# Tail of the expert phase: last block's down projection moved to the transpose banks, its evacuation divided between ScalarE and VectorE

A Trainium2 kernel in raw Bass, reviewed for correctness before it was run.

## The reference

~~~python
import math
import jax
import jax.numpy as jnp
from jax import lax
import numpy as np
D_MODEL = 1024
BATCH = 1
SEQ = 1024
DEPTH = 1
DEC_BATCH = 8
DEC_SEQ = 8
PAST_LEN = 1024
PAGE_SIZE = 128
N_HEADS = 16
HEAD_DIM = 64
N_KV_HEADS = 4
GQA_GROUP = N_HEADS // N_KV_HEADS
WINDOW = 128
ATTN_BLOCK = WINDOW
Q_DIM = N_HEADS * HEAD_DIM
KV_DIM = N_KV_HEADS * HEAD_DIM
N_BUCKETS = 32
MAX_EXACT = N_BUCKETS // 2
MAX_DISTANCE = 128
D_CONV = D_MODEL
CONV_WIDTH = 31
N_GROUPS = 4
EXPERTS_PER_GROUP = 8
N_EXPERTS = N_GROUPS * EXPERTS_PER_GROUP
TOP_K = 2
D_EXPERT = 256
MOE_BLOCK = 128
EPS = 1e-6
IN_DIM = 2 * D_CONV + Q_DIM + 2 * KV_DIM + 2 * D_MODEL
SPLITS = [D_CONV, 2 * D_CONV, 2 * D_CONV + Q_DIM, 2 * D_CONV + Q_DIM + KV_DIM,
          2 * D_CONV + Q_DIM + 2 * KV_DIM, 2 * D_CONV + Q_DIM + 2 * KV_DIM + D_MODEL]
kernel_name = "hybrid_conformer_swa_hmoe_step"
def rmsnorm(x, g):
    xf = x.astype(jnp.float32)
    y = xf * lax.rsqrt(jnp.mean(xf * xf, axis=-1, keepdims=True) + EPS)
    return (y * g.astype(jnp.float32)).astype(x.dtype)
def layernorm(x, g, b):
    xf = x.astype(jnp.float32)
    xc = xf - jnp.mean(xf, axis=-1, keepdims=True)
    var = jnp.mean(xc * xc, axis=-1, keepdims=True)
    y = xc * lax.rsqrt(var + EPS) * g.astype(jnp.float32) + b.astype(jnp.float32)
    return y.astype(x.dtype)
def t5_bucket(dist):
    n = jnp.maximum(dist, 0)
    nf = jnp.maximum(n, 1).astype(jnp.float32)
    large = MAX_EXACT + (jnp.log(nf / MAX_EXACT) / math.log(MAX_DISTANCE / MAX_EXACT)
                         * (N_BUCKETS - MAX_EXACT)).astype(jnp.int32)
    return jnp.where(n < MAX_EXACT, n, jnp.minimum(large, N_BUCKETS - 1))
def project(xn, w_in, q_norm_g, k_norm_g):
    lead = xn.shape[:-1]
    h = xn @ w_in
    a, b, q, k, v, ga, gb = jnp.split(h, SPLITS, axis=-1)
    glu = a * jax.nn.sigmoid(b)
    q = rmsnorm(q.reshape(lead + (N_KV_HEADS, GQA_GROUP, HEAD_DIM)), q_norm_g)
    k = rmsnorm(k.reshape(lead + (N_KV_HEADS, HEAD_DIM)), k_norm_g)
    v = v.reshape(lead + (N_KV_HEADS, HEAD_DIM))
    return glu, q, k, v, ga, gb
def conv_branch(glu_hist, w_dw, b_dw, conv_ln_g, conv_ln_b, w_conv_out, b_conv_out):
    y = lax.conv_general_dilated(glu_hist, w_dw[:, None, :], window_strides=(1,), padding='VALID',
                                 dimension_numbers=('NWC', 'WIO', 'NWC'),
                                 feature_group_count=D_CONV) + b_dw
    y = jax.nn.silu(layernorm(y, conv_ln_g, conv_ln_b))
    return y @ w_conv_out + b_conv_out
def window_attention(q, k, v, q_pos, k_pos, rel_bias, attn_sinks):
    s = jnp.einsum('...qkgd,...skd->...qskg', q, k).astype(jnp.float32) * (HEAD_DIM ** -0.5)
    dist = q_pos[..., :, None] - k_pos[..., None, :]
    valid = (dist >= 0) & (dist < WINDOW) & (k_pos[..., None, :] >= 0)
    bias = rel_bias.reshape(N_BUCKETS, N_KV_HEADS, GQA_GROUP)[t5_bucket(dist)].astype(jnp.float32)
    s = jnp.where(valid[..., None, None], s + bias, -jnp.inf)
    sink = jnp.broadcast_to(attn_sinks.reshape(N_KV_HEADS, GQA_GROUP).astype(jnp.float32),
                            s.shape[:-3] + (1,) + s.shape[-2:])
    p = jax.nn.softmax(jnp.concatenate([s, sink], axis=-3), axis=-3)[..., :-1, :, :]
    return jnp.einsum('...qskg,...skd->...qkgd', p.astype(v.dtype), v)
def hier_moe(xn, w_grp, b_grp, w_router, b_router, w_gate, w_up, w_down):
    t = xn.shape[0]
    g_logits = (xn @ w_grp).astype(jnp.float32) + b_grp.astype(jnp.float32)
    grp = jnp.argmax(g_logits, axis=-1)
    p_grp = jnp.take_along_axis(jax.nn.softmax(g_logits, axis=-1), grp[:, None], axis=-1)
    e_logits = ((xn @ w_router).astype(jnp.float32) + b_router.astype(jnp.float32)).reshape(
        t, N_GROUPS, EXPERTS_PER_GROUP)
    e_logits = jnp.take_along_axis(e_logits, grp[:, None, None], axis=1)[:, 0]
    top_p, top_i = lax.top_k(jax.nn.softmax(e_logits, axis=-1), TOP_K)
    weights = p_grp * top_p / jnp.sum(top_p, axis=-1, keepdims=True)
    eid = grp[:, None].astype(jnp.int32) * EXPERTS_PER_GROUP + top_i.astype(jnp.int32)
    n_pairs = t * TOP_K
    e_flat = eid.reshape(n_pairs)
    order = jnp.argsort(e_flat).astype(jnp.int32)
    e_sorted = e_flat[order]
    counts = jnp.bincount(e_flat, length=N_EXPERTS).astype(jnp.int32)
    starts = jnp.cumsum(counts) - counts
    pcounts = (counts + MOE_BLOCK - 1) // MOE_BLOCK * MOE_BLOCK
    pends = jnp.cumsum(pcounts)
    pstarts = pends - pcounts
    dest = pstarts[e_sorted] + jnp.arange(n_pairs, dtype=jnp.int32) - starts[e_sorted]
    n_blocks = -(-(n_pairs + N_EXPERTS * (MOE_BLOCK - 1)) // MOE_BLOCK)
    rows = n_blocks * MOE_BLOCK
    tok_buf = jnp.zeros((rows,), jnp.int32).at[dest].set(order // TOP_K)
    w_buf = jnp.zeros((rows,), jnp.float32).at[dest].set(weights.reshape(n_pairs)[order])
    blk_start = jnp.arange(n_blocks, dtype=jnp.int32) * MOE_BLOCK
    blk_expert = jnp.minimum(jnp.sum(blk_start[:, None] >= pends[None, :], axis=1), N_EXPERTS - 1)
    xb = xn[tok_buf].reshape(n_blocks, MOE_BLOCK, D_MODEL)
    def expert_block(args):
        xblk, e = args
        hid = jax.nn.silu(xblk @ w_gate[e]) * (xblk @ w_up[e])
        return hid @ w_down[e]
    yb = lax.map(expert_block, (xb, blk_expert)).reshape(rows, D_MODEL)
    return jnp.zeros_like(xn).at[tok_buf].add(yb * w_buf[:, None].astype(yb.dtype))
def finish_layer(x, conv_out, attn_o, ga, gb, w_attn_out, w_out, norm_ffn_g,
                 w_grp, b_grp, w_router, b_router, w_gate, w_up, w_down):
    bsz, t = x.shape[0], x.shape[1]
    attn_out = attn_o.reshape(bsz, t, Q_DIM) @ w_attn_out
    merged = jax.nn.sigmoid(ga) * conv_out + jax.nn.sigmoid(gb) * attn_out
    h = x + merged @ w_out
    hn = rmsnorm(h, norm_ffn_g).reshape(bsz * t, D_MODEL)
    return h + hier_moe(hn, w_grp, b_grp, w_router, b_router, w_gate, w_up, w_down).reshape(bsz, t, D_MODEL)
def setup_inputs(seed: int = 0) -> dict:
    key = jax.random.key(seed)
    ks = jax.random.split(key, 28)
    def nrm(k, shape, scale):
        return jax.random.normal(k, shape, jnp.float32) * scale
    return {
        "x_prompt": nrm(ks[0], (BATCH, SEQ, D_MODEL), 1.0),
        "x_sample": nrm(ks[1], (DEC_BATCH, DEC_SEQ, D_MODEL), 1.0),
        "state_conv": nrm(ks[2], (DEC_BATCH, CONV_WIDTH - 1, D_CONV), 0.5),
        "cache_k": nrm(ks[3], (DEC_BATCH, WINDOW, N_KV_HEADS, HEAD_DIM), 1.0),
        "cache_v": nrm(ks[4], (DEC_BATCH, WINDOW, N_KV_HEADS, HEAD_DIM), 1.0),
        "norm_attn_g": 1.0 + nrm(ks[5], (D_MODEL,), 0.05),
        "w_in": nrm(ks[6], (D_MODEL, IN_DIM), D_MODEL ** -0.5),
        "q_norm_g": 1.0 + nrm(ks[7], (HEAD_DIM,), 0.05),
        "k_norm_g": 1.0 + nrm(ks[8], (HEAD_DIM,), 0.05),
        "rel_bias": nrm(ks[9], (N_BUCKETS, N_HEADS), 0.5),
        "attn_sinks": nrm(ks[10], (N_HEADS,), 0.5),
        "w_dw": nrm(ks[11], (CONV_WIDTH, D_CONV), CONV_WIDTH ** -0.5),
        "b_dw": nrm(ks[12], (D_CONV,), 0.02),
        "conv_ln_g": 1.0 + nrm(ks[13], (D_CONV,), 0.05),
        "conv_ln_b": nrm(ks[14], (D_CONV,), 0.02),
        "w_conv_out": nrm(ks[15], (D_CONV, D_MODEL), D_CONV ** -0.5),
        "b_conv_out": nrm(ks[16], (D_MODEL,), 0.02),
        "w_attn_out": nrm(ks[17], (Q_DIM, D_MODEL), Q_DIM ** -0.5),
        "w_out": nrm(ks[18], (D_MODEL, D_MODEL), D_MODEL ** -0.5),
        "norm_ffn_g": 1.0 + nrm(ks[19], (D_MODEL,), 0.05),
        "w_grp": nrm(ks[20], (D_MODEL, N_GROUPS), D_MODEL ** -0.5),
        "b_grp": nrm(ks[21], (N_GROUPS,), 0.01),
        "w_router": nrm(ks[22], (D_MODEL, N_EXPERTS), D_MODEL ** -0.5),
        "b_router": nrm(ks[23], (N_EXPERTS,), 0.01),
        "w_gate": nrm(ks[24], (N_EXPERTS, D_MODEL, D_EXPERT), D_MODEL ** -0.5),
        "w_up": nrm(ks[25], (N_EXPERTS, D_MODEL, D_EXPERT), D_MODEL ** -0.5),
        "w_down": nrm(ks[26], (N_EXPERTS, D_EXPERT, D_MODEL), D_EXPERT ** -0.5),
    }
def reference(x_prompt, x_sample, state_conv, cache_k, cache_v, norm_attn_g, w_in, q_norm_g, k_norm_g,
              rel_bias, attn_sinks, w_dw, b_dw, conv_ln_g, conv_ln_b, w_conv_out, b_conv_out,
              w_attn_out, w_out, norm_ffn_g, w_grp, b_grp, w_router, b_router, w_gate, w_up, w_down):
    y_prompt = x_prompt
    y_sample = x_sample
    for _layer in range(DEPTH):
        bsz, t = y_prompt.shape[0], y_prompt.shape[1]
        xn = rmsnorm(y_prompt, norm_attn_g)
        glu, q, k, v, ga, gb = project(xn, w_in, q_norm_g, k_norm_g)
        glu_hist = jnp.concatenate([jnp.zeros((bsz, CONV_WIDTH - 1, D_CONV), glu.dtype), glu], axis=1)
        conv_out = conv_branch(glu_hist, w_dw, b_dw, conv_ln_g, conv_ln_b, w_conv_out, b_conv_out)
        nblk = t // ATTN_BLOCK
        qb = q.reshape(bsz, nblk, ATTN_BLOCK, N_KV_HEADS, GQA_GROUP, HEAD_DIM)
        kb = k.reshape(bsz, nblk, ATTN_BLOCK, N_KV_HEADS, HEAD_DIM)
        vb = v.reshape(bsz, nblk, ATTN_BLOCK, N_KV_HEADS, HEAD_DIM)
        k_band = jnp.concatenate([jnp.concatenate([jnp.zeros_like(kb[:, :1]), kb[:, :-1]], axis=1), kb], axis=2)
        v_band = jnp.concatenate([jnp.concatenate([jnp.zeros_like(vb[:, :1]), vb[:, :-1]], axis=1), vb], axis=2)
        q_pos = jnp.arange(t, dtype=jnp.int32).reshape(nblk, ATTN_BLOCK)
        k_pos = jnp.concatenate([q_pos - ATTN_BLOCK, q_pos], axis=-1)
        o = window_attention(qb, k_band, v_band, q_pos, k_pos, rel_bias, attn_sinks)
        o = o.reshape(bsz, t, N_KV_HEADS, GQA_GROUP, HEAD_DIM)
        y_prompt = finish_layer(y_prompt, conv_out, o, ga, gb, w_attn_out, w_out, norm_ffn_g,
                                w_grp, b_grp, w_router, b_router, w_gate, w_up, w_down)
        state_conv_prompt = glu_hist[:, -(CONV_WIDTH - 1):]
        cache_k_prompt = k[:, -WINDOW:]
        cache_v_prompt = v[:, -WINDOW:]
        xn = rmsnorm(y_sample, norm_attn_g)
        glu, q, k, v, ga, gb = project(xn, w_in, q_norm_g, k_norm_g)
        glu_hist = jnp.concatenate([state_conv.astype(glu.dtype), glu], axis=1)
        conv_out = conv_branch(glu_hist, w_dw, b_dw, conv_ln_g, conv_ln_b, w_conv_out, b_conv_out)
        k_all = jnp.concatenate([cache_k.astype(k.dtype), k], axis=1)
        v_all = jnp.concatenate([cache_v.astype(v.dtype), v], axis=1)
        q_pos = PAST_LEN + jnp.arange(y_sample.shape[1], dtype=jnp.int32)
        k_pos = jnp.concatenate([PAST_LEN - WINDOW + jnp.arange(WINDOW, dtype=jnp.int32), q_pos])
        o = window_attention(q, k_all, v_all, q_pos, k_pos, rel_bias, attn_sinks)
        y_sample = finish_layer(y_sample, conv_out, o, ga, gb, w_attn_out, w_out, norm_ffn_g,
                                w_grp, b_grp, w_router, b_router, w_gate, w_up, w_down)
        state_conv_sample = glu_hist[:, -(CONV_WIDTH - 1):]
        cache_k_sample = k_all[:, -WINDOW:]
        cache_v_sample = v_all[:, -WINDOW:]
    return (y_prompt, y_sample, state_conv_prompt, cache_k_prompt, cache_v_prompt,
            state_conv_sample, cache_k_sample, cache_v_sample)
_drawn_inputs = setup_inputs
def setup_inputs(seed=0):
    import zlib
    import numpy as np
    out = dict(_drawn_inputs(seed))
    spreads = {}
    factors = {'q_norm_g': 2.931,
     'attn_sinks': 7.774,
     'conv_ln_b': 3.376,
     'b_grp': 23.667,
     'b_router': 2.704}
    for name, (base, spread) in spreads.items():
        noise = np.random.default_rng([zlib.crc32(name.encode()), seed]).standard_normal(out[name].shape)
        drawn = base * np.exp(spread * noise) if base else spread * noise
        out[name] = jnp.asarray(drawn.astype(out[name].dtype))
    for name, factor in factors.items():
        out[name] = (out[name] * factor).astype(out[name].dtype)
    return out
~~~

## The kernel before

This version passed the check below.

Parts that the change does not touch are left out, as marked.

~~~python
from contextlib import ExitStack
import numpy as np
import concourse.bass as bass
from concourse import mybir
F32 = mybir.dt.float32
F16 = mybir.dt.float16
I32 = mybir.dt.int32
U32 = mybir.dt.uint32
ALU = mybir.AluOpType
ACT = mybir.ActivationFunctionType
AX = mybir.AxisListType
ds = bass.ds
P = 128
D = 1024
KC = D // P
SEQ = 1024
NSEQ, DSEQ = 8, 8
T = SEQ + NSEQ * DSEQ
NT = SEQ // P
TT = NT + 1
TP = TT * P
THIRD = 364
TM = 3 * THIRD
TS = NSEQ * DSEQ
HS = TS // 2
SU = 8
HD, NH, NKV = 64, 16, 4
GQ = NH // NKV
KVW = NKV * HD
QKVW = D + 2 * KVW
WIN = 128
SW = WIN + HS
NB = 32
RW = 383
COPIES = 32
TAPS = 31
HIST = TAPS - 1
SLEN = HIST + DSEQ
GLU_W = HIST + SEQ + NSEQ * SLEN
COL_A, COL_B, COL_Q, COL_GA, COL_GB = 0, D, 2 * D, 2 * D + QKVW, 3 * D + QKVW
IN_DIM = 4 * D + QKVW
NG, EPG = 4, 8
NE = NG * EPG
DE = 256
BLK = 128
NOV = 16
NBLK = NE + 2 * NOV
NCOL = (T + BLK - 1) // BLK * NE + 1
RP = 8 + NE
LANES, LANE_BITS = 4, 5
EPS = 1e-6
NEG = -1.0e30
S_X, S_W, S_H = 64.0, 128.0, 32.0
UNSCALE = 1.0 / (S_X * S_W)
S_LOGIT = S_X * S_X * 8.0
class OnChip:
    pass
def mm3(pe, out, stat, mov, start, stop):
    pe.matmul(out, stat[0], mov[0], start=start, stop=False)
    pe.matmul(out, stat[0], mov[1], start=False, stop=False)
# ... lines 61 to 67 left out
def attention_phase(nc, sem, g, A):
    with ExitStack() as c:
        def sb(name, shape, dt):
            return c.enter_context(nc.sbuf_tensor(name, shape, dt))
        def ps(name, shape, dt):
            return c.enter_context(nc.psum_tensor(name, shape, dt))
# ... lines 74 to 254 left out
        def _(act):
# ... lines 256 to 263 left out
            def x_turned(t):
                act.wait_ge(xT_done, t + 1)
                act.activation(g.xnT_h[:, :, t * P:(t + 1) * P], psT[:], ACT.Copy, scale=S_X).then_inc(x_high, 1)
            def early_piece(t, nb):
                act.wait_ge(proj_done, 3 * t + nb + 1)
# ... lines 269 to 279 left out
            def turned(dst, use):
                act.wait_ge(T_done, use + 1)
                act.activation(dst, psT[:], ACT.Copy, scale=S_X).then_inc(T_high, 1)
            def split_qkv(t):
                act.wait_ge(T_done, use_q(t) + 1)
                act.activation(qT_h[:], psT[:], ACT.Copy, scale=gq64[:, 0:1]).then_inc(T_high, 1)
                act.wait_ge(kT_done, t + 1)
                act.wait_ge(o_done, 4 * t)
# ... lines 288 to 332 left out
            def turned_p(t, grp, first):
# ... lines 334 to 336 left out
                act.wait_ge(T_done, use_p(t, grp) + 1)
                act.activation(pT_h[:, grp % 2, 0:n], psT[:, 0:n], ACT.Copy, scale=S_X).then_inc(T_high, 1)
            def cut_feature(n):
                act.wait_ge(feat_ld[n], 16)
# ... lines 341 to 372 left out
        def _(dve):
# ... lines 374 to 392 left out
            def norms(t):
# ... lines 394 to 404 left out
                dve.tensor_scalar(k2[:], slot(kn, t).rearrange("p (h d) -> p h d", d=HD).unsqueeze(2)
                                  .to_broadcast([P, NKV, 2, HD]), 1.0, None, ALU.mult).then_inc(k2_done, 1)
            def low_turned(dst, high, use):
                dve.wait_ge(T_high, use + 1)
# ... lines 409 to 420 left out
            def logits(t, grp, lo):
# ... lines 422 to 429 left out
                dve.wait_ge(s_free, 4 * n + 4)
                dve.tensor_scalar(ntop[:, s], top[:, s], -1.0, None, ALU.mult).then_inc(ntop_done, 1)
                dve.tensor_tensor(sk[:, s], sink[:, grp * GQ:(grp + 1) * GQ], top[:, s],
                                  ALU.subtract).then_inc(sk_done, 1)
# ... lines 434 to 475 left out
            dve.wait_ge(gk_ld, 16)
            dve.tensor_scalar(gq64[:], gq[:], S_X, None, ALU.mult).then_inc(setup_done, 1)
            dve.wait_ge(snk_ld, 32)
            x_scale(7)
# ... lines 480 to 735 left out
def conv_phase(nc, sem, g, A):
    with ExitStack() as c:
        def sb(name, shape, dt):
            return c.enter_context(nc.sbuf_tensor(name, shape, dt))
        W32 = 3
        NP = 5 * KC + 2
# ... lines 742 to 757 left out
        NC = (TM + P - 1) // P
# ... lines 759 to 761 left out
        psa = c.enter_context(nc.psum_tensor("c_psa", [P, 3, 512], F32))
        psm = c.enter_context(nc.psum_tensor("c_psm", [P, 2, 512], F32))
# ... lines 764 to 835 left out
        NTAP = TAPS - 1
# ... lines 837 to 1122 left out
        def _(dve):
# ... lines 1124 to 1126 left out
            dve.sem_inc(w_low, W32 + 1)
            dve.tensor_scalar(g.s_nsink[:], g.s_nsink[:], -1.0, None, ALU.mult).then_inc(s_sink, 1)
            def low(n, pos):
                dve.wait_ge(w_high, n + 1)
# ... lines 1131 to 1167 left out
            def sample_softmax():
# ... lines 1169 to 1186 left out
                dve.wait_ge(vec_ld, 16)
                dve.tensor_scalar(halves[:], vecs[:, 1:3], 0.5, None, ALU.mult).then_inc(setup, 1)
            def sample_denominators():
                dve.wait_ge(s_exp, SU + 1)
# ... lines 1191 to 1295 left out
            dve.wait_ge(setup, 5)
            dve.tensor_scalar(token_var[:, 0:NC - 1], psb_var[:, 0:NC - 1], EPS, None, ALU.add).then_inc(v_done, 1)
            dve.tensor_scalar(token_var[0:TM - SEQ, NC - 1:NC], psb_var[0:TM - SEQ, NC - 1:NC], EPS, None,
                              ALU.add).then_inc(v_done, 1)
# ... lines 1300 to 1363 left out
        def _(pe):
# ... lines 1365 to 1527 left out
            def merged(j, s):
# ... lines 1529 to 1534 left out
                if n > 3:
                    pe.wait_ge(m_out, n - 3)
                cols = slice(s * THIRD, (s + 1) * THIRD)
                for k in range(KC):
                    if n == 0:
                        pe.wait_ge(lo_done, k + 1)
                    last = mm3(pe, m_banks[n % 4], (w_h[:, pos, k], w_l[pos][:, k]),
                               (g.caT_h[:, k, cols], g.caT_l[:, k, cols]), k == 0, k == KC - 1)
                last.then_inc(m_mm, 1)
            for j in range(KC):
# ... lines 1545 to 1548 left out
def ffn_phase(nc, sem, g, A):
    with ExitStack() as c:
        def sb(name, shape, dt):
            return c.enter_context(nc.sbuf_tensor(name, shape, dt))
        def ps(name, shape, dt):
            return c.enter_context(nc.psum_tensor(name, shape, dt))
        GU = 2 * DE
        HK = KC // 2
        W_GU, W_DN = KC * GU, 2 * D
# ... lines 1558 to 1571 left out
        hT = xnT_f[:, rest + 2 * D + 3 * DE:rest + 2 * D + 4 * DE].bitcast(F16).rearrange("p (a k n) -> p a k n", a=2, k=2)
        hT_h, hT_l = hT[:, 0], hT[:, 1]
        lastT_h, lastT_l = (big_f[:, rest:rest + 2 * D].bitcast(F16).rearrange("p (b a k n) -> p b a k n", b=2, a=2, k=KC)[:, a, 0, 0:2]
                            for a in range(2))
        xT = big_f[:, rest:rest + 2 * D].bitcast(F16).rearrange("p (b a k n) -> p b a k n", b=2, a=2, k=KC)
# ... lines 1577 to 1583 left out
        hn = sb("o_hn", [P, 2, D], F32)
        y_o = hn
        room = sb("o_room", [P, W_GU + W_DN], F32)
        gu32.append(room[:, 0:W_GU].rearrange("p (k n) -> p k n", k=KC))
# ... lines 1588 to 1629 left out
        table = sb("r_table", [P, NE], U32)
        part = sb("r_part", [P, NE], F32)
        in_slot = xnT_f[:, rest + 2 * D + 2 * DE:rest + 2 * D + 4 * DE].bitcast(F16).rearrange("p (k t n) -> p k t n", k=2, t=4)
        at_expert = upper[:].bitcast(F16).rearrange("p (k t n) -> p k t n", k=2, t=4)
        ctl = sb("r_ctl", [1, NBLK + NOV + 1], I32)
        r_h_f, r_l_f = (buf[:].rearrange("p k n -> p (k n)").bitcast(F32) for buf in (r_h, r_l))
        cnt = r_h_f[0:1, 0:5 * NE].rearrange("p (a n) -> p a n", a=5)
        cnt_i = r_l_f[0:1, 0:NE + 2].bitcast(I32)
        late = r_l_f[0:1, 2 * NE:2 * NE + 4 * NOV].rearrange("p (a n) -> p a n", a=4)
        cmp = hnT_f[0:1, 0:NOV * NE].rearrange("p (b n) -> p b n", b=NOV)
        psH = ps("o_psH", [P, 2, D], F32)
        psT = ps("o_psT", [P, KC, P], F32)
        psM = ps("o_psM", [P, 512], F32)
        psN = ps("o_psN", [P, 512], F32)
        psR = psM[:, 0:TT * NE].rearrange("p (t n) -> p t n", n=NE)
        psC = psH[:, 1, 0:NE]
        psS = psM[:, TT * NE:(TT + 1) * NE]
        psL = psN[:, 2 * P:2 * P + RP]
        psG = [bank[:, 0:DE].rearrange("p (j n) -> p j n", j=2) for bank in (psH[:, 0, 0:512], psH[:, 0, 512:D])]
        psU = [bank[:, 0:DE].rearrange("p (j n) -> p j n", j=2) for bank in (psM, psN)]
        psY = psH[:, 1]
        r_ld, rb_ld, gain_ld, iota_ld, upper_ld, unused_st = (
            sem("o_" + n) for n in ("r_ld", "rb_ld", "gain_ld", "iota_ld", "upper_ld", "unused_st"))
        x_ld = (sem("o_x_ld0"), sem("o_x_ld1"), sem("o_x_ld2"))
        mm, h_done, sum_done, mean_done, rstd_done, hn_done, hn_st, h_st = (
            sem("o_" + n) for n in ("mm", "h", "sum", "mean", "rstd", "hn", "hn_st", "h_st"))
        T_done, T_high, T_low, l_mm, l_done, r_cut = (
            sem("o_" + n) for n in ("T", "T_high", "T_low", "l_mm", "l", "r_cut"))
        picked_done = sem("r_picked")
        in_slot_done, table_mm, table_done = sem("r_in_slot"), sem("r_table_mm"), sem("r_table_done")
        step, gexp, gexp_out, eexp, eexp_out, both_done, rank_mm, slots_done, toks, scat, ctl_done = (
            sem("r_" + n) for n in ("step", "gexp", "gexp_out", "eexp", "eexp_out", "both", "rank_mm", "slots", "toks",
                                    "scat", "ctl"))
        pairs_ld, late_ld, xg_zero, all_out = sem("e_pairs_ld"), sem("e_late_ld"), sem("e_xg_zero"), sem("e_all_out")
        gather_go, scatter_go = sem("e_gather_go"), sem("e_scatter_go")
        gu_ld = tuple((sem("e_gu_ld0" + n), sem("e_gu_ld1" + n)) for n in "abcdx")
        d_ld = tuple(sem("e_d_ld" + n) for n in "abcdx")
        xg_ld = (sem("e_xg_ld0"), sem("e_xg_ld1"))
        y_st = (sem("e_y_st0"), sem("e_y_st1"))
        gu_high, gu_low = (sem("e_gu_high0"), sem("e_gu_high1")), (sem("e_gu_low0"), sem("e_gu_low1"))
        d_high, d_low = sem("e_d_high"), sem("e_d_low")
        xT_done, xT_high, xT_low, g_mm, gu_mm, sg_done, hid_done = (
            sem("e_" + n) for n in ("xT", "xT_high", "xT_low", "g_mm", "gu_mm", "sg", "hid"))
        hT_high, hT_low, y_mm, y_out = (sem("e_" + n) for n in ("hT_high", "hT_low", "y_mm", "y_out"))
        idx_done, idx_y_done = sem("e_idx"), sem("e_idx_y")
        block = c.enter_context(nc.Block())
        halves = (slice(0, HK), slice(HK, KC))
        ROUNDS = 5
        STATIC = 4 * ROUNDS + 8
        BATCHES = ((0, 4), (4, 7), (7, TT))
        PICKS = (1, 2, 4)
        MARKS = (1, 3, 6)
# ... lines 1682 to 1690 left out
        def token(b):
            return pairs.bitcast(U32)[:, ds(b, 1), 0]
        def weight(b):
            return pairs[:, ds(b, 1), 1]
        def rounds(eng):
            eng.wait_ge(ctl_done, 1)
            return eng.value_load(ctl[0:1, NBLK + NOV:NBLK + NOV + 1], min_val=6, max_val=6 + NOV // 2)
        @block.sync
        def _(sp):
# ... lines 1700 to 1721 left out
            def late_column(i):
                col = sp.value_load(ctl[0:1, NBLK + i:NBLK + i + 1], min_val=0, max_val=NCOL - 1)
                sp.dma_start(pairs[:, NE + 2 * i + 1], by_column[ds(col, 1)].rearrange("n p a -> (n p) a")).then_inc(late_ld, 16)
            load_x(0)
            sp.dma_start(r32, A["w_rt"]).then_inc(r_ld, 16)
# ... lines 1727 to 1748 left out
            load_expert(4, 2, 0)
            sp.dma_start(pairs[:, NE:].rearrange("p b a -> p (b a)"), A["c_unused"][:, 0:4 * NOV]).then_inc(late_ld, 16)
            load_up(5, 3, 0)
            load_up(5, 3, 1)
# ... lines 1753 to 1756 left out
            load_down(5, 3)
            few = rounds(sp)
            sp.wait_ge(l_mm, TT)
            load_down(6, 4)
            sp.wait_ge(scat, 16 * 2 * TT)
            sp.wait_ge(late_ld, 16)
            for i in range(0, 6):
                late_column(i)
# ... lines 1765 to 1774 left out
            load_down(7, 0, 3)
            for i in range(13, NOV):
                late_column(i)
            for b in range(9, STATIC):
# ... lines 1779 to 1787 left out
            def load_down_any(b, f):
                e = sp.value_load(ctl[0:1, ds(b, 1)], min_val=0, max_val=NE - 1)
                sp.wait_ge(d_low, b - 3)
                sp.dma_start(d32[f].rearrange("p k n -> p (k n)"),
                             A["w_dn"][ds(e, 1)].rearrange("a p n -> (a p) n")).then_inc(d_ld[f], 16)
            with sp.Fori(ROUNDS, few) as v:
                for q in range(4):
                    load_up_any(4 * v + 8 + q, q + 1)
                    load_down_any(4 * v + 7 + q, q)
            load_down_any(4 * few + 7, 0)
            sp.wait_ge(y_st[0], 32 * few + 64)
            sp.sem_inc(all_out, 1)
            sp.wait_ge(y_st[1], 32 * few + 64)
            sp.sem_inc(all_out, 1)
        @block.gpsimd
        def _(pool):
# ... lines 1804 to 1811 left out
            def scatter_pairs(n):
                pool.wait_ge(slots_done, n + 1)
                for t in range(*BATCHES[n]):
                    rows = P if t < NT else TS
                    for k in range(2):
                        pool.indirect_dma_start(out=A["pair_dram"],
                                                out_offset=bass.IndirectOffsetOnAxis(ap=dest[0:rows, k, t:t + 1], axis=0),
                                                in_=pair[0:rows, k, t, :], in_offset=None).then_inc(scat, 16)
            def gather_static(b):
                if b > 1:
                    pool.wait_ge(xT_done, b - 1)
                pool.indirect_dma_start(out=xg[:, b % 2], out_offset=None, in_=A["hn_dram"],
                                        in_offset=bass.IndirectOffsetOnAxis(ap=table[:, b:b + 1], axis=0),
                                        bounds_check=T - 1, oob_is_err=False).then_inc(xg_ld[b % 2], 16)
            def scatter_static(b):
                pool.wait_ge(y_out, b + 1)
                pool.indirect_dma_start(out=A["y_all"],
                                        out_offset=bass.IndirectOffsetOnAxis(ap=table[:, b:b + 1], axis=0),
                                        in_=y_o[:, b % 2], in_offset=None, compute_op=ALU.add,
                                        bounds_check=T - 1, oob_is_err=False).then_inc(y_st[b % 2], 16)
            def gather(b, p, u):
                pool.wait_ge(xg_ld[p], 16 * u)
                pool.tensor_copy(idx[:, p:p + 1], token(b)).then_inc(idx_done, 1)
                pool.wait_ge(idx_done, b - 7)
                pool.wait_ge(xT_done, b - 1)
                pool.sem_inc(gather_go, 1)
                pool.indirect_dma_start(out=xg[:, p], out_offset=None, in_=A["hn_dram"],
                                        in_offset=bass.IndirectOffsetOnAxis(ap=idx[:, p:p + 1], axis=0),
                                        bounds_check=T - 1, oob_is_err=False).then_inc(xg_ld[p], 16)
            def scatter(b, p, u):
                pool.wait_ge(y_st[p], 16 * u)
                pool.tensor_copy(idx_y[:, p:p + 1], token(b)).then_inc(idx_y_done, 1)
                pool.wait_ge(idx_y_done, b - 2)
                pool.wait_ge(y_out, b + 1)
                pool.sem_inc(scatter_go, 1)
                pool.indirect_dma_start(out=A["y_all"],
                                        out_offset=bass.IndirectOffsetOnAxis(ap=idx_y[:, p:p + 1], axis=0),
                                        in_=y_o[:, p], in_offset=None, compute_op=ALU.add,
                                        bounds_check=T - 1, oob_is_err=False).then_inc(y_st[p], 16)
            pool.iota(pair[:].bitcast(U32)[:, :, :, 0], [[0, 2], [P, TT]], base=0, channel_multiplier=1).then_inc(toks, 1)
            pool.wait_ge(toks, 1)
            pool.wait_ge(unused_st, 16)
            for t in range(TT):
                root(t)
                store_hn(t)
                if t == 6:
                    scatter_pairs(0)
            scatter_pairs(1)
            pool.wait_ge(hn_st, 16 * TT)
            pool.wait_ge(xg_zero, 1)
            pool.wait_ge(table_done, 3)
            gather_static(0)
            gather_static(1)
            scatter_pairs(2)
            pool.wait_ge(h_st, 16 * TT)
            for b in range(2, 6):
                gather_static(b)
            scatter_static(0)
            gather_static(6)
            scatter_static(1)
            gather_static(7)
            scatter_static(2)
            few = rounds(pool)
            pool.wait_ge(pairs_ld, 16)
            pool.wait_ge(late_ld, 16 * NOV + 16)
            with pool.Fori(0, few) as v:
                for q in range(4):
                    gather(4 * v + 8 + q, q % 2, 2 * v + 4 + q // 2)
                    scatter(4 * v + 3 + q, (q + 1) % 2, 2 * v + (q + 3) // 2)
            for q in range(5):
                scatter(4 * few + 3 + q, (q + 1) % 2, 2 * few + (q + 3) // 2)
        @block.scalar
        def _(act):
            def turned(t):
                act.wait_ge(T_done, t + 1)
                act.wait_ge(l_mm, t)
                act.activation(hnT_h, psT[:], ACT.Copy, scale=S_X).then_inc(T_high, 1)
            def squares(t):
                act.wait_ge(h_done, t + 1)
                act.wait_ge(mean_done, t)
                if t > 1:
                    act.wait_ge(hn_st, 16 * (t - 1))
                act.activation(hn[:, t % 2], x_in[:, t % 3], ACT.Square, accum_out=ss[:]).then_inc(sum_done, 1)
            def exps(n):
                a, b = BATCHES[n]
                act.wait_ge(gexp, PICKS[n])
                act.activation(gex[:, a:b], gex[:, a:b], ACT.Exp).then_inc(gexp_out, 1)
                act.wait_ge(eexp, PICKS[n])
                act.activation(ratio[:, a:b], ratio[:, a:b], ACT.Exp).then_inc(eexp_out, 1)
# ... lines 1901 to 1909 left out
            def rows(b, p):
                act.wait_ge(xT_done, b + 1)
                act.activation(xT_h[:, p], psT[:], ACT.Copy, scale=S_X).then_inc(xT_high, 1)
            def gate(b, p):
                act.wait_ge(g_mm, b + 1)
                act.wait_ge(hid_done, b)
                act.activation(sg, psG[p], ACT.Silu, scale=UNSCALE).then_inc(sg_done, 1)
            def hidden(b):
                act.wait_ge(hid_done, b + 1)
                act.wait_ge(y_mm, b)
                act.activation(hT_h, hid, ACT.Copy, scale=UNSCALE * S_H).then_inc(hT_high, 1)
            def last_hidden(b):
                act.wait_ge(hid_done, b + 1)
                act.wait_ge(gu_mm, b)
                act.activation(lastT_h, hid, ACT.Copy, scale=UNSCALE * S_H).then_inc(hT_high, 1)
            def result(b, p, u, first=False):
                act.wait_ge(y_mm, b + 1)
                if not first:
                    act.wait_ge(y_st[p], 16 * u)
                act.activation(y_o[:, p], psY, ACT.Copy, scale=weight(b)).then_inc(y_out, 1)
            def body(b, p, up, down, u, first=False):
                gate(b, p)
                act.wait_ge(gu_mm, b + 1)
                cut(up, p, 0)
                if not first or p:
                    result(b - 1, 1 - p, u if p else u - 1, first)
                rows(b + 2, p)
                hidden(b)
                cut(up, p, 1)
                if not first or p:
                    cut_down(down, 1 - p)
            act.wait_ge(r_ld, 16)
            act.activation(r_h[:], r32, ACT.Copy, scale=S_W).then_inc(r_cut, 1)
# ... lines 1943 to 1966 left out
            act.wait_ge(scat, 16 * 2 * TT)
            act.dma_start(pairs[:, 0:NE], A["pair_dram"].rearrange("(p n) a -> p n a", p=P)[:, 0:NE]).then_inc(pairs_ld, 16)
            body(0, 0, staged(2), staged(1), 0, True)
            act.wait_ge(pairs_ld, 16)
            body(1, 1, staged(3), staged(2), 0, True)
            for b in range(2, STATIC - 2):
                body(b, b % 2, staged(b + 2), staged(b + 1), b // 2)
            few = rounds(act)
            with act.Fori(ROUNDS, few) as v:
                for q in range(4):
                    body(4 * v + 6 + q, q % 2, staged_up(q, v), staged_down(q, v), 2 * v + 3 + q // 2)
            b, u = 4 * few + 6, 2 * few + 3
            gate(b, 0)
            result(b - 1, 1, u - 1)
            hidden(b)
            cut_down(staged_down(0, few), 1)
            gate(b + 1, 1)
            last_hidden(b + 1)
            result(b, 0, u)
            result(b + 1, 1, u)
        @block.vector
        def _(dve):
            steps = []
            def done(ins):
                steps.append(1)
                ins.then_inc(step, 1)
                dve.wait_ge(step, len(steps))
            def residual(t):
                dve.wait_ge(mm, t + 1)
                dve.wait_ge(x_ld[t % 3], 16 * (t // 3 + 1))
                dve.scalar_tensor_tensor(x_in[:, t % 3], psH[:, t % 2], UNSCALE, x_in[:, t % 3], op0=ALU.mult,
                                         op1=ALU.add).then_inc(h_done, 1)
            def mean(t):
                dve.wait_ge(sum_done, t + 1)
                dve.tensor_scalar(ms[:], ss[:], 1.0 / D, EPS, ALU.mult, ALU.add).then_inc(mean_done, 1)
            def normed(t):
                dve.wait_ge(rstd_done, t + 1)
                dve.scalar_tensor_tensor(hn[:, t % 2], x_in[:, t % 3], rstd[:, 0:1], gain, op0=ALU.mult,
                                         op1=ALU.mult).then_inc(hn_done, 1)
            def turned(t):
                dve.wait_ge(T_high, t + 1)
                dve.scalar_tensor_tensor(hnT_l, psT[:], S_X, hnT_h, op0=ALU.mult, op1=ALU.subtract).then_inc(T_low, 1)
            def logits(t):
                dve.wait_ge(l_mm, t + 1)
# ... lines 2011 to 2067 left out
            def tokens(n):
                dve.wait_ge(table_mm, n + 1)
                if n == 0:
                    dve.tensor_scalar(part[:], psS, float(T), None, ALU.add).then_inc(table_done, 1)
                else:
                    dve.wait_ge(table_done, n)
                    dve.tensor_tensor(part[:] if n == 1 else table[:], psS, part[:], ALU.add).then_inc(table_done, 1)
            def shares(n):
                a, b = BATCHES[n]
# ... lines 2077 to 2082 left out
                dve.wait_ge(toks, 1)
                dve.tensor_scalar(pair[:, 0, a:b, 1], den[:, 2, a:b], 1.0 / (S_H * S_W), None, ALU.mult)
                done(dve.scalar_tensor_tensor(pair[:, 1, a:b, 1], den[:, 2, a:b], 1.0 / (S_H * S_W), ratio[:, a:b],
                                              op0=ALU.mult, op1=ALU.mult))
# ... lines 2087 to 2127 left out
            def control_blocks():
                which = iota[0:1, 0:NOV]
                done(dve.tensor_tensor(cmp, iota[0:1, 0:NE].unsqueeze(1).to_broadcast([1, NOV, NE]),
                                       late[:, 0].unsqueeze(2).to_broadcast([1, NOV, NE]), ALU.is_equal))
                done(dve.tensor_tensor(cmp, cmp, cnt[:, 2].unsqueeze(1).to_broadcast([1, NOV, NE]), ALU.mult))
                done(dve.tensor_reduce(late[:, 1], cmp, AX.X, ALU.add))
                done(dve.tensor_tensor(late[:, 1], which, late[:, 1], ALU.subtract))
                done(dve.scalar_tensor_tensor(late[:, 1], late[:, 1], float(NE), late[:, 0], op0=ALU.mult, op1=ALU.add))
                done(dve.tensor_scalar(late[:, 1], late[:, 1], float(NE), float(NCOL - 1), ALU.add, ALU.min))
                done(dve.tensor_scalar(late[:, 0], late[:, 0], float(NE - 1), None, ALU.min))
                dve.tensor_copy(ctl[:, 0:NE], iota[0:1, 0:NE])
                for spare in range(2):
                    dve.tensor_copy(ctl[:, NE:NBLK].rearrange("p (b a) -> p b a", a=2)[:, :, spare], late[:, 0])
                dve.tensor_copy(ctl[:, NBLK:NBLK + NOV], late[:, 1])
                done(dve.tensor_scalar(cnt_i[:, NE:NE + 1], cnt[:, 1, NE - 1:NE], 13.0, None, ALU.add))
                dve.tensor_scalar(ctl[:, NBLK + NOV:], cnt_i[:, NE:NE + 1], 1, None, ALU.arith_shift_right).then_inc(ctl_done, 1)
            def low(b, load, p, half):
                dve.wait_ge(gu_high[half], b + 1)
# ... lines 2146 to 2152 left out
            def rows(b, p):
                dve.wait_ge(xT_high, b + 1)
                dve.scalar_tensor_tensor(xT_l[:, p], psT[:], S_X, xT_h[:, p], op0=ALU.mult,
                                         op1=ALU.subtract).then_inc(xT_low, 1)
            def gate(b, p):
# ... lines 2158 to 2161 left out
            def hidden(b):
                dve.wait_ge(hT_high, b + 1)
                dve.scalar_tensor_tensor(hT_l, hid, UNSCALE * S_H, hT_h, op0=ALU.mult,
                                         op1=ALU.subtract).then_inc(hT_low, 1)
            def last_hidden(b):
                dve.wait_ge(hT_high, b + 1)
                dve.scalar_tensor_tensor(lastT_l, hid, UNSCALE * S_H, lastT_h, op0=ALU.mult,
                                         op1=ALU.subtract).then_inc(hT_low, 1)
            def body(b, p, up, down, first=False):
                gate(b, p)
                low(b + 2, up, p, 0)
# ... lines 2173 to 2175 left out
                if not first:
                    low_down(b + 1, down, 1 - p)
            dve.memset(one[:], 1.0)
            done(dve.memset(ones[:], 1.0))
# ... lines 2180 to 2187 left out
            done(dve.tensor_copy(below_T[:], pair[:].bitcast(U32)[:, 0, :, 0]))
            done(dve.tensor_scalar(below_T[:], below_T[:], -float(T), None, ALU.add))
            for t in range(TT):
                residual(t)
# ... lines 2192 to 2232 left out
            experts_of(2)
            slots(2)
            control_groups()
            rows(0, 0)
            control_blocks()
            rows(1, 1)
            for b in range(STATIC - 2):
                body(b, b % 2, staged(b + 2), staged(b + 1), b == 0)
            few = rounds(dve)
            with dve.Fori(ROUNDS, few) as v:
                for q in range(4):
                    body(4 * v + 6 + q, q % 2, staged_up(q, v), staged_down(q, v))
            b = 4 * few + 6
            gate(b, 0)
            hidden(b)
            low_down(b + 1, staged_down(0, few), 1)
            gate(b + 1, 1)
            last_hidden(b + 1)
        @block.tensor
        def _(pe):
            def quarter(t, i):
                cols = slice(i // 2 * 512, (i // 2 + 1) * 512)
                for k in range(i % 2 * HK, (i % 2 + 1) * HK):
                    last = mm3(pe, psH[:, t % 2, cols], (g.mT_h[:, k, t * P:(t + 1) * P], g.mT_l[:, k, t * P:(t + 1) * P]),
                               (wo_h[:, k, cols], wo_l[:, k, cols]), k == 0, k == KC - 1)
                if i == 3:
                    last.then_inc(mm, 1)
            def keep_warm(n):
                for i in range(n):
                    pe.matmul(psH[:, 1, 512:D], gu_h[:, 0, i % KC, 0:P], gu_h[:, 0, i % KC], start=True, stop=True)
            def turn_h(t):
                pe.wait_ge(hn_done, t + 1)
                pe.wait_ge(T_low, t)
                for k in range(KC):
                    last = pe.transpose(psT[:, k, :], hn[:, t % 2, k * P:(k + 1) * P], g.ident[:])
                last.then_inc(T_done, 1)
            def route(t):
                pe.wait_ge(T_low, t + 1)
                pe.wait_ge(l_done, t)
                for k in range(KC):
                    last = mm3(pe, psL, (hnT_h[:, k, :], hnT_l[:, k, :]), (r_h[:, k, :], r_l[:, k, :]), k == 0,
                               k == KC - 1)
                last.then_inc(l_mm, 1)
# ... lines 2276 to 2302 left out
            def turn(b, p, u):
                pe.wait_ge(xg_ld[p], 16 * u + 16)
                pe.wait_ge(xT_low, b)
                for k in range(KC):
                    last = pe.transpose(psT[:, k, :], xg[:, p, k * P:(k + 1) * P], g.ident[:])
                last.then_inc(xT_done, 1)
            def gate_up(b, p, first=False, part=range(4)):
                if part[0] == 0:
                    pe.wait_ge(gu_low[0], b + 1)
                    pe.wait_ge(gu_low[1], b + 1)
                    pe.wait_ge(xT_low, b + 1)
                    if not first:
                        pe.wait_ge(hid_done, b - 1)
                for j in part:
                    cols = slice(j * P, (j + 1) * P)
                    for k in range(KC):
                        last = mm3(pe, (psG, psU)[j // 2][p][:, j % 2], (gu_h[:, p, k, cols], gu_l[:, p, k, cols]),
                                   (xT_h[:, p, k, :], xT_l[:, p, k, :]), k == 0, k == KC - 1)
                    if j % 2:
                        last.then_inc((g_mm, gu_mm)[j // 2], 1)
            def down(b, p, part=(0, 1), hT_h=hT_h, hT_l=hT_l):
                if 0 in part:
                    pe.wait_ge(d_low, b + 1)
                    pe.wait_ge(hT_low, b + 1)
                    pe.wait_ge(y_out, b)
                for n in part:
                    cols = slice(n * 512, (n + 1) * 512)
                    for k in range(2):
                        last = mm3(pe, psY[:, cols], (hT_h[:, k, :], hT_l[:, k, :]),
                                   (d_h[:, p, k, cols], d_l[:, p, k, cols]), k == 0, k == 1)
                if 1 in part:
                    last.then_inc(y_mm, 1)
            for t in range(TT):
                if t > 1:
                    pe.wait_ge(h_done, t - 1)
                quarter(t, 0)
                if t == 1:
                    pe.wait_ge(r_cut, 2)
                if t > 1:
                    route(t - 2)
                if t == 6:
                    pe.wait_ge(step, 2)
                    ranks(0)
                if t == 7:
                    place(0)
                quarter(t, 1)
                quarter(t, 2)
# ... lines 2350 to 2372 left out
            gate_up(0, 0, True, range(2, 4))
            turn(2, 0, 1)
            gate_up(1, 1, True)
            down(0, 0)
            turn(3, 1, 1)
            few = rounds(pe)
            with pe.Fori(0, few + 1) as v:
                for i in range(2, 6):
                    b, p = 4 * v + i, i % 2
                    gate_up(b, p)
                    down(b - 1, 1 - p)
                    turn(b + 2, p, 2 * v + i // 2 + 1)
            b = 4 * few + 6
            gate_up(b, 0)
            down(b - 1, 1)
            gate_up(b + 1, 1)
            down(b, 0, (0,))
            down(b, 0, (1,))
            down(b + 1, 1, hT_h=lastT_h, hT_l=lastT_l)
def program(nc, arrays, debug=None):
    A = dict(arrays)
    A["dist_dram"] = nc.dram_tensor("dist_dram", [COPIES * NH, RW], F32).ap()
    A["gates"] = nc.dram_tensor("gates", [2 * KC, P, TM], F32).ap()
    A["hn_dram"] = nc.dram_tensor("hn_dram", [TP, D], F32).ap()
    A["pair_dram"] = nc.dram_tensor("pair_dram", [P * NCOL, 2], F32).ap()
    g = OnChip()
    with ExitStack() as c:
        def sb(name, shape, dt, ctx=c):
            return ctx.enter_context(nc.sbuf_tensor(name, shape, dt))
        held = []
        def sem(name):
            held.append(nc.alloc_semaphore(name=name))
            return held[-1]
        def phase_end():
            nc.clear_and_free_semaphores(list(held))
            held.clear()
            nc.all_engine_barrier()
# ... lines 2410 to 2419 left out
        with ExitStack() as c1:
# ... lines 2421 to 2426 left out
            g.psb = c1.enter_context(nc.psum_tensor("c_psb", [P, 3, 512], F32))
# ... lines 2428 to 2457 left out
def layout(x_prompt, x_sample, state_conv, cache_k, cache_v, norm_attn_g, w_in, q_norm_g, k_norm_g, rel_bias,
# ... lines 2459 to 2481 left out
    inside = (dist >= 0) & (dist < WIN)
    c_bucket = ((bucket[None, :] == np.arange(NB)[:, None]) & inside[None, :]).astype(f)
    c_mask = np.broadcast_to(np.where(inside, f(0), f(NEG * S_LOGIT)), (NH, RW))
    return {k: np.ascontiguousarray(v) for k, v in {
        "x_all": x_all, "norm_attn_g": norm_attn_g, "w_in": w_in, "gq2": np.concatenate([q_norm_g] * 2)[:, None],
        "k_norm_g": k_norm_g, "rel_bias": even_heads_first(rel_bias), "attn_sinks": even_heads_first(attn_sinks),
        "cache_k": cache_k.reshape(NSEQ, WIN, KVW), "cache_v": cache_v.reshape(NSEQ, WIN, KVW),
# ... lines 2489 to 2501 left out
OUTPUTS = {"y_all": (TP, D), "sc_prompt": (D, HIST), "ck_prompt": (WIN, KVW), "cv_prompt": (WIN, KVW),
           "sc_sample": (D, NSEQ, HIST), "ck_sample": (NSEQ, WIN, KVW), "cv_sample": (NSEQ, WIN, KVW)}
def kernel(**inputs):
# ... lines 2505 to 2508 left out
    aps = {n: nc.dram_tensor(n, a.shape, mybir.dt.from_np(a.dtype), kind="ExternalInput").ap()
           for n, a in arrays.items()}
    aps.update({n: nc.dram_tensor(n, s, F32, kind="ExternalOutput").ap() for n, s in OUTPUTS.items()})
# ... lines 2512 to 2520 left out
~~~

## The change

The last expert block's down projection no longer has to wait for the previous block's result to leave `psY`. It accumulates into `psLast`, a flat view of the two `psT` banks, which are idle once the last rows have been transposed. ScalarE then scales and evacuates columns 0:512 while VectorE does columns 512:D. Each half adds one to `y_out`, and the final scatter waits for both, which shortens the serial tail of the phase.

~~~diff
--- before.py
+++ after.py
@@ -1647,8 +1647,9 @@
         psL = psN[:, 2 * P:2 * P + RP]
         psG = [bank[:, 0:DE].rearrange("p (j n) -> p j n", j=2) for bank in (psH[:, 0, 0:512], psH[:, 0, 512:D])]
         psU = [bank[:, 0:DE].rearrange("p (j n) -> p j n", j=2) for bank in (psM, psN)]
         psY = psH[:, 1]
+        psLast = psT[:].rearrange("p k n -> p (k n)")
         r_ld, rb_ld, gain_ld, iota_ld, upper_ld, unused_st = (
             sem("o_" + n) for n in ("r_ld", "rb_ld", "gain_ld", "iota_ld", "upper_ld", "unused_st"))
         x_ld = (sem("o_x_ld0"), sem("o_x_ld1"), sem("o_x_ld2"))
         mm, h_done, sum_done, mean_done, rstd_done, hn_done, hn_st, h_st = (
@@ -1837,13 +1838,13 @@
                 pool.sem_inc(gather_go, 1)
                 pool.indirect_dma_start(out=xg[:, p], out_offset=None, in_=A["hn_dram"],
                                         in_offset=bass.IndirectOffsetOnAxis(ap=idx[:, p:p + 1], axis=0),
                                         bounds_check=T - 1, oob_is_err=False).then_inc(xg_ld[p], 16)
-            def scatter(b, p, u):
+            def scatter(b, p, u, parts=1):
                 pool.wait_ge(y_st[p], 16 * u)
                 pool.tensor_copy(idx_y[:, p:p + 1], token(b)).then_inc(idx_y_done, 1)
                 pool.wait_ge(idx_y_done, b - 2)
-                pool.wait_ge(y_out, b + 1)
+                pool.wait_ge(y_out, b + parts)
                 pool.sem_inc(scatter_go, 1)
                 pool.indirect_dma_start(out=A["y_all"],
                                         out_offset=bass.IndirectOffsetOnAxis(ap=idx_y[:, p:p + 1], axis=0),
                                         in_=y_o[:, p], in_offset=None, compute_op=ALU.add,
@@ -1878,9 +1879,9 @@
                 for q in range(4):
                     gather(4 * v + 8 + q, q % 2, 2 * v + 4 + q // 2)
                     scatter(4 * v + 3 + q, (q + 1) % 2, 2 * v + (q + 3) // 2)
             for q in range(5):
-                scatter(4 * few + 3 + q, (q + 1) % 2, 2 * few + (q + 3) // 2)
+                scatter(4 * few + 3 + q, (q + 1) % 2, 2 * few + (q + 3) // 2, 2 if q == 4 else 1)
         @block.scalar
         def _(act):
             def turned(t):
                 act.wait_ge(T_done, t + 1)
@@ -1982,9 +1983,11 @@
             cut_down(staged_down(0, few), 1)
             gate(b + 1, 1)
             last_hidden(b + 1)
             result(b, 0, u)
-            result(b + 1, 1, u)
+            act.wait_ge(y_mm, b + 2)
+            act.wait_ge(y_st[1], 16 * u)
+            act.activation(y_o[:, 1, 0:512], psLast[:, 0:512], ACT.Copy, scale=weight(b + 1)).then_inc(y_out, 1)
         @block.vector
         def _(dve):
             steps = []
             def done(ins):
@@ -2247,8 +2250,13 @@
             hidden(b)
             low_down(b + 1, staged_down(0, few), 1)
             gate(b + 1, 1)
             last_hidden(b + 1)
+            dve.wait_ge(y_mm, b + 2)
+            dve.wait_ge(y_st[1], 32 * few + 48)
+            dve.wait_ge(pairs_ld, 16)
+            dve.wait_ge(late_ld, 16 * NOV + 16)
+            dve.tensor_scalar(y_o[:, 1, 512:D], psLast[:, 512:D], weight(b + 1), None, ALU.mult).then_inc(y_out, 1)
         @block.tensor
         def _(pe):
             def quarter(t, i):
                 cols = slice(i // 2 * 512, (i // 2 + 1) * 512)
@@ -2319,17 +2327,18 @@
                         last = mm3(pe, (psG, psU)[j // 2][p][:, j % 2], (gu_h[:, p, k, cols], gu_l[:, p, k, cols]),
                                    (xT_h[:, p, k, :], xT_l[:, p, k, :]), k == 0, k == KC - 1)
                     if j % 2:
                         last.then_inc((g_mm, gu_mm)[j // 2], 1)
-            def down(b, p, part=(0, 1), hT_h=hT_h, hT_l=hT_l):
+            def down(b, p, part=(0, 1), hT_h=hT_h, hT_l=hT_l, out=psY):
                 if 0 in part:
                     pe.wait_ge(d_low, b + 1)
                     pe.wait_ge(hT_low, b + 1)
-                    pe.wait_ge(y_out, b)
+                    if out is psY:
+                        pe.wait_ge(y_out, b)
                 for n in part:
                     cols = slice(n * 512, (n + 1) * 512)
                     for k in range(2):
-                        last = mm3(pe, psY[:, cols], (hT_h[:, k, :], hT_l[:, k, :]),
+                        last = mm3(pe, out[:, cols], (hT_h[:, k, :], hT_l[:, k, :]),
                                    (d_h[:, p, k, cols], d_l[:, p, k, cols]), k == 0, k == 1)
                 if 1 in part:
                     last.then_inc(y_mm, 1)
             for t in range(TT):
@@ -2387,9 +2396,9 @@
             down(b - 1, 1)
             gate_up(b + 1, 1)
             down(b, 0, (0,))
             down(b, 0, (1,))
-            down(b + 1, 1, hT_h=lastT_h, hT_l=lastT_l)
+            down(b + 1, 1, hT_h=lastT_h, hT_l=lastT_l, out=psLast)
 def program(nc, arrays, debug=None):
     A = dict(arrays)
     A["dist_dram"] = nc.dram_tensor("dist_dram", [COPIES * NH, RW], F32).ap()
     A["gates"] = nc.dram_tensor("gates", [2 * KC, P, TM], F32).ap()
~~~

## The check

The check is the build for the chip, then a run in the instruction-level simulator with its race detector on. The run must end, and the outputs must be finite and agree with the reference within bounds. The ways it can end:

A. it passes
B. a data race: two accesses to the same memory (SBUF, PSUM or DRAM) that nothing orders, a PSUM bank conflict among them
C. a semaphore race: a wait that different increments can meet, or an increment or clear that is not ordered with a wait and can change what the wait sees
D. deadlock or hang: instructions wait on each other for ever, whether the build finds the cycle, the simulator stops, or the run times out
E. NaN or inf turns up in an output or on the way
F. wrong values: finite, but they differ from the reference by more than the check allows
G. a read of memory that was never written or still holds another tile's data, or an access out of bounds
H. the build refuses the kernel: no space, an operand or instruction that the hardware rules do not allow, or a check of the builder such as low-precision accumulation
I. the chip stops the program with an error

## The review, before the run

Let N = 4·few + 6 be the block named `b` in the tails. The last block is N + 1. With few = 6 these are 30 and 31.

**`psT` reuse: safe.** The last transposes are `turn(b + 2, p, …)` for block N + 1. ScalarE reads them in `rows`, and VectorE reads them after `xT_high`. `gate_up(b + 1, 1)` waits `xT_low` ≥ N + 2, so both reads have finished before `down(…, out=psLast)` is issued. Nothing writes `psT` afterwards.

**Banks: safe.** `psT` is 4 KiB per partition, two banks. Columns 0:512 and 512:D fall in separate banks, so the ScalarE and VectorE reads do not collide. Both wait `y_mm` ≥ N + 2, which follows the last matmul. Each column group starts with `start=True` in its own bank, so stale accumulate bits do not matter. `psY` is still guarded by `y_out` for every other block.

**`y_o[:, 1]` reuse: safe.** Both halves wait `y_st[1]` ≥ 32·few + 48. That is 2·few + 3 scatters of odd blocks, up to block N − 1.

**`pairs` on VectorE: safe.** It waits `pairs_ld` 16 and `late_ld` 16·NOV + 16 = 272, which is all 17 DMAs. The index reaches at most 4·14 + 7 = 63, inside NBLK = 64. The per-partition scalar is at a register offset, as ScalarE's `scale=weight(b)` already is. Some doubt remains about whether the builder takes that form on VectorE.

**Progress: safe.** VectorE's new waits follow `last_hidden(b + 1)`, which supplies the last `hT_low` that PE needs. The `y_st[1]` wait depends on the scatter of N − 1, which needs only ScalarE's earlier results.

**Totals: correct.** ScalarE's `result` calls for blocks 0..N give N + 1 increments, and the two halves bring `y_out` to N + 3. The last scatter waits `b + parts` = N + 1 + 2 = N + 3. The final `y_st` waits are unchanged and still match.

**The intermediate `y_out` wait: least trusted.** Before the change only ScalarE incremented `y_out`, in order, so `y_out` ≥ k + 1 meant that block k was in `y_o`. Now VectorE increments it too.

The scatter of block N waits `pool.wait_ge(y_out, b + parts)` with parts = 1, so ≥ N + 1. After `result` of N − 1 the count is N. The next increment should be ScalarE's `result(b, 0, u)`. VectorE's half can also supply it unless something orders it after that result.

Tracing what VectorE waits for:
- `y_mm` ≥ N + 2 depends on PE's `down(b + 1, …, out=psLast)`. The new `if out is psY:` skips exactly the `y_out` wait that would have ordered it after `result(b, 0, u)`.
- That matmul's `hT_low` depends on ScalarE's `last_hidden(b + 1)`, which comes before `result(b, 0, u)` in the ScalarE program.
- `y_st[1]` ≥ 32·few + 48 depends on the scatter of N − 1, which needs only `y_out` ≥ N.
- The `pairs` waits are long satisfied.

So nothing orders VectorE's increment after ScalarE's result for block N. With few = 6, `y_out` can go from 30 to 31 through VectorE's half of block 31. The wait ≥ 31 then releases the scatter of block 30 from `y_o[:, 0]` while ScalarE may still be writing it.

The usual timing hides this. ScalarE normally evacuates N while PE spends about a dozen 512-column matmuls on N + 1, so simulated values would probably be right. The race detector looks for order rather than luck, and this wait can be met by increments from two unordered engines. A separate semaphore for VectorE's half would close it.

The earlier wait ≥ N is safe, because VectorE's increment follows the scatter of N − 1 through `y_st[1]`. The final wait ≥ N + 3 needs every increment.

**Numerics:** the same fp32 scaling is done on both engines.

Chances: A 16%, B 7%, C 70%, D 1%, E 0.5%, F 1.5%, G 1%, H 2.5%, I 0.5%.

Forecast: C

## The result

The version failed with a semaphore race.

~~~text
SemaphoreRace: DVE (I-11486) increments semaphore 179:e_y_out from 32 to 33 and is not ordered after Pool (I-9780)'s wait for it >= 31, which can be met by Activation (I-10579) (incremented it to 31) and also by this update: on hardware the wait may pass after either.
~~~

## The repair

A later version passed the same check. Against the failing version:

~~~diff
--- before.py
+++ after.py
@@ -1665,18 +1665,19 @@
         gather_go, scatter_go = sem("e_gather_go"), sem("e_scatter_go")
         gu_ld = tuple((sem("e_gu_ld0" + n), sem("e_gu_ld1" + n)) for n in "abcdx")
         d_ld = tuple(sem("e_d_ld" + n) for n in "abcdx")
         xg_ld = (sem("e_xg_ld0"), sem("e_xg_ld1"))
         y_st = (sem("e_y_st0"), sem("e_y_st1"))
         gu_high, gu_low = (sem("e_gu_high0"), sem("e_gu_high1")), (sem("e_gu_low0"), sem("e_gu_low1"))
         d_high, d_low = sem("e_d_high"), sem("e_d_low")
         xT_done, xT_high, xT_low, g_mm, gu_mm, sg_done, hid_done = (
             sem("e_" + n) for n in ("xT", "xT_high", "xT_low", "g_mm", "gu_mm", "sg", "hid"))
+        y_right = sem("e_y_right")
         hT_high, hT_low, y_mm, y_out = (sem("e_" + n) for n in ("hT_high", "hT_low", "y_mm", "y_out"))
         idx_done, idx_y_done = sem("e_idx"), sem("e_idx_y")
         block = c.enter_context(nc.Block())
         halves = (slice(0, HK), slice(HK, KC))
         ROUNDS = 5
         STATIC = 4 * ROUNDS + 8
         BATCHES = ((0, 4), (4, 7), (7, TT))
         PICKS = (1, 2, 4)
         MARKS = (1, 3, 6)
@@ -1833,23 +1834,25 @@
             def gather(b, p, u):
                 pool.wait_ge(xg_ld[p], 16 * u)
                 pool.tensor_copy(idx[:, p:p + 1], token(b)).then_inc(idx_done, 1)
                 pool.wait_ge(idx_done, b - 7)
                 pool.wait_ge(xT_done, b - 1)
                 pool.sem_inc(gather_go, 1)
                 pool.indirect_dma_start(out=xg[:, p], out_offset=None, in_=A["hn_dram"],
                                         in_offset=bass.IndirectOffsetOnAxis(ap=idx[:, p:p + 1], axis=0),
                                         bounds_check=T - 1, oob_is_err=False).then_inc(xg_ld[p], 16)
-            def scatter(b, p, u, parts=1):
+            def scatter(b, p, u, right=0):
                 pool.wait_ge(y_st[p], 16 * u)
                 pool.tensor_copy(idx_y[:, p:p + 1], token(b)).then_inc(idx_y_done, 1)
                 pool.wait_ge(idx_y_done, b - 2)
-                pool.wait_ge(y_out, b + parts)
+                pool.wait_ge(y_out, b + 1)
+                if right:
+                    pool.wait_ge(y_right, right)
                 pool.sem_inc(scatter_go, 1)
                 pool.indirect_dma_start(out=A["y_all"],
                                         out_offset=bass.IndirectOffsetOnAxis(ap=idx_y[:, p:p + 1], axis=0),
                                         in_=y_o[:, p], in_offset=None, compute_op=ALU.add,
                                         bounds_check=T - 1, oob_is_err=False).then_inc(y_st[p], 16)
             pool.iota(pair[:].bitcast(U32)[:, :, :, 0], [[0, 2], [P, TT]], base=0, channel_multiplier=1).then_inc(toks, 1)
             pool.wait_ge(toks, 1)
             pool.wait_ge(unused_st, 16)
             for t in range(TT):
@@ -1874,19 +1877,19 @@
             scatter_static(2)
             few = rounds(pool)
             pool.wait_ge(pairs_ld, 16)
             pool.wait_ge(late_ld, 16 * NOV + 16)
             with pool.Fori(0, few) as v:
                 for q in range(4):
                     gather(4 * v + 8 + q, q % 2, 2 * v + 4 + q // 2)
                     scatter(4 * v + 3 + q, (q + 1) % 2, 2 * v + (q + 3) // 2)
             for q in range(5):
-                scatter(4 * few + 3 + q, (q + 1) % 2, 2 * few + (q + 3) // 2, 2 if q == 4 else 1)
+                scatter(4 * few + 3 + q, (q + 1) % 2, 2 * few + (q + 3) // 2, q // 4)
         @block.scalar
         def _(act):
             def turned(t):
                 act.wait_ge(T_done, t + 1)
                 act.wait_ge(l_mm, t)
                 act.activation(hnT_h, psT[:], ACT.Copy, scale=S_X).then_inc(T_high, 1)
             def squares(t):
                 act.wait_ge(h_done, t + 1)
                 act.wait_ge(mean_done, t)
@@ -2249,19 +2252,19 @@
             gate(b, 0)
             hidden(b)
             low_down(b + 1, staged_down(0, few), 1)
             gate(b + 1, 1)
             last_hidden(b + 1)
             dve.wait_ge(y_mm, b + 2)
             dve.wait_ge(y_st[1], 32 * few + 48)
             dve.wait_ge(pairs_ld, 16)
             dve.wait_ge(late_ld, 16 * NOV + 16)
-            dve.tensor_scalar(y_o[:, 1, 512:D], psLast[:, 512:D], weight(b + 1), None, ALU.mult).then_inc(y_out, 1)
+            dve.tensor_scalar(y_o[:, 1, 512:D], psLast[:, 512:D], weight(b + 1), None, ALU.mult).then_inc(y_right, 1)
         @block.tensor
         def _(pe):
             def quarter(t, i):
                 cols = slice(i // 2 * 512, (i // 2 + 1) * 512)
                 for k in range(i % 2 * HK, (i % 2 + 1) * HK):
                     last = mm3(pe, psH[:, t % 2, cols], (g.mT_h[:, k, t * P:(t + 1) * P], g.mT_l[:, k, t * P:(t + 1) * P]),
                                (wo_h[:, k, cols], wo_l[:, k, cols]), k == 0, k == KC - 1)
                 if i == 3:
                     last.then_inc(mm, 1)
~~~

## Which parts matter

Each of these was run through the same check:

- only the part of the repair at lines 1674 to 1674 (from `hT_high, hT_low, y_mm, y_out = (sem("e_" + n) for n in ("hT_high", "hT`) of the failing version: failed with a semaphore race, as before
- only the part of the repair at lines 1883 to 1883 (from `scatter(4 * few + 3 + q, (q + 1) % 2, 2 * few + (q + 3) // 2, 2 if q =`) of the failing version: failed with a data race ("RaceCondition: Single-core race (core 0) / READ(o_hn) without proper synchronization with prior op WRITE(o_hn) which is Activation instruction #1002, but this READ is only synchronized with Activation instructions through #995. The current op is SDMA packets on SWDGE queue 0 (qPoolDynamic) engines 0,1,2,3,4,5,6,7,8,9,10,11,12,13,14,15 (#187 on engine 0). / Prior Instruction I-10474 : ACT Activation out=[dt.float32@o_hn_set+1024:[[2048, 128], [1, 1024]]] in=[dt.float32@o_psH_set+1024:[[2048, 128], [1, 1024]], 0, dt.float32@big_set:R[Activation_tmp_10472][")
- the repair without its part at lines 1883 to 1883 (from `scatter(4 * few + 3 + q, (q + 1) % 2, 2 * few + (q + 3) // 2, 2 if q =`) of the failing version: deadlocked ("DeadlockException: Deadlock detected! / simulate(): machine quiescent with 6 timeline(s) still parked — deadlock: /   core 0 I-11472: parked on SemWait { wait: SyncWait { sync_type: semaphore, id: 177, ant_name: Some("e_hT_high"), wait_mode: sem_ge_reg, wait_value: None, wait_reg: Some("DVE_tmp_11463") }, receive_overhead_ns: 7 }")
- the repair without its part at lines 2258 to 2258 (from `dve.tensor_scalar(y_o[:, 1, 512:D], psLast[:, 512:D], weight(b + 1), N`) of the failing version: failed with a semaphore race, as before

## Why

**The fault.** Before the change, only ScalarE incremented `y_out`, and in program order. A wait for `y_out` ≥ k + 1 therefore meant that block k was in `y_o`. The change adds a second producer on another engine: `dve.tensor_scalar(y_o[:, 1, 512:D], psLast[:, 512:D], weight(b + 1), None, ALU.mult).then_inc(y_out, 1)`.

**The numbers.** Let N = 4·few + 6. `result` for blocks 0..N gives N + 1 increments, and the two halves of block N + 1 bring the total to N + 3. The message shows VectorE taking the count from 32 to 33, so N + 3 = 33, N = 30 and few = 6. Pool's wait for ≥ 31 is `pool.wait_ge(y_out, b + parts)` with b = 30 and parts = 1, the scatter of block 30 at `q` = 3.

**The missing order.** ScalarE supplies the 31st increment with `result(b, 0, u)`. Nothing orders VectorE's increment after it, or after Pool's wait:

- `y_mm` ≥ 32 follows `down(b + 1, 1, hT_h=lastT_h, hT_l=lastT_l, out=psLast)`. The guard `if out is psY:` skips the `y_out` wait for this call.
- That matmul needs ScalarE's `last_hidden(b + 1)`, which precedes `result(b, 0, u)` in ScalarE's program.
- `y_st[1]` ≥ 32·few + 48 = 240 needs fifteen odd scatters, blocks 1 to 29. The scatter of block 29 asks no more of `y_out` than ≥ 30.
- The `pairs_ld` and `late_ld` waits concern loads that finished long before.

VectorE could therefore take `y_out` from 30 to 31 and release the scatter of block 30 while `y_o[:, 0]` is not yet written. In the run ScalarE came first. The checker objects because either increment could meet the wait.

**The repair.** VectorE's half now increments `y_right`, which leaves ScalarE as the only producer of `y_out`. The last scatter waits for `y_out` ≥ N + 2 and also for `y_right` ≥ 1, so it still needs both halves. This is a cure: each wait can again be met only by the increments it is meant for.

**What the part runs decide.**
- Declaring the semaphore alone (line 1674) leaves the race.
- The repair without line 2258 still has the race, so moving VectorE's increment is the part that removes it.
- Line 1883 alone passes `q // 4` to the old parameter `parts`. That gives 0 for the first four tail scatters and 1 for the last, so each waits one increment too few. The data race on `o_hn` is a new fault that the partial edit creates.
- The repair without line 1883 passes the old values as `right`. The first tail scatter, block 27, then waits for `y_right` ≥ 1, and VectorE supplies that only at its end.

**The cycle in that last run.** ScalarE's order is `gate(b, 0)`, `result(b - 1, 1, u - 1)`, `hidden(b)`. That `result` needs fourteen odd scatters, block 27's included, and Pool has not issued it. ScalarE never reaches `hidden(b)`, so VectorE parks on `e_hT_high` in its own `hidden(b)`, before its `y_right` increment. The printed waiter fits this. The other parked engines' lines are not printed.

**Not part of the fault.** The use of `psLast`, the bank split and VectorE's four waits stay as they were in the passing version.

**Not settled.** No run shows whether an extra wait on `y_out` before VectorE's increment would also satisfy the check (not run).

## On a chip

It could do harm on a chip: by the code, if VectorE's increment came first, the scatter of block 30 could add block 28's old result, or a half-written tile, from `y_o[:, 0]` into `y_all`. The Trainium skill's page "Trainium Architecture — The Big Picture" says that engines run in parallel and synchronise only through semaphores. No chip run is shown, and in the simulator ScalarE came first, so how often it would happen is unknown.

## The review in hindsight

The review was right in both letter and place. The deciding step was to ask who could supply the next increment after "the count is N", and then to trace each of VectorE's waits back to its source. It found that `if out is psY:` skips "exactly the `y_out` wait that would have ordered it". Its numbers for few = 6, a wait for ≥ 31 and a total of N + 3 = 33, agree with the message. The remedy it named, a separate semaphore for VectorE's half, is the one that passed.

One small gap is in "The usual timing hides this". That estimate looks only at the matmul time. `result(b, 0, u)` also waits for `y_st[0]`, the scatter of block N − 2, while VectorE waits for `y_st[1]`, the scatter of block N − 1. A late completion on `y_st[0]` could also hold ScalarE back.

## What to carry to other kernels

When work that signalled a counting semaphore from one engine is divided between two engines, the final total may still be right while an earlier wait becomes ambiguous. Check every intermediate wait on that semaphore, and for each ask whether the new engine's increment is ordered after it. If it is ordered neither after that wait nor after the increments the wait counts, give the second engine its own semaphore and let the consumer wait on both. When a helper's parameter changes meaning, change its call sites in the same edit: here the changed call site alone led to a data race, and the repair without it to a deadlock.
